# A change to a kernel

A Trainium2 kernel in Tile for eight cores. Each change is traced through the code before it is run; then its result is given, and at the end why.

## The inputs

From the reference program:

~~~python
D_MODEL = 2048
BATCH = 1
SEQ = 512
DEPTH = 1
HEAD_DIM = 64
N_HEADS_TOTAL = D_MODEL // HEAD_DIM
N_HEADS_A = N_HEADS_TOTAL // 4
N_KV_A = N_HEADS_A // 4
N_HEADS_B = N_HEADS_TOTAL // 4
N_HEADS_C = N_HEADS_TOTAL // 2
BLOCK = 128
WINDOW_A = 128
DILATED_PAIRS = ((128, 1), (512, 4), (2048, 16))
N_BUCKETS = 32
T5_MAX_DIST = 2048
D_FF = 256 * (-(-(8 * D_MODEL // 3) // 256))
CONV_WIDTH = 3
EPS = 1e-6
NEG_INF = -1e30
A_Q = N_HEADS_A * HEAD_DIM
A_KV = N_KV_A * HEAD_DIM
B_W = N_HEADS_B * HEAD_DIM
C_W = N_HEADS_C * HEAD_DIM
IN_WIDTH = A_Q + 2 * A_KV + 3 * B_W + 3 * C_W
MIX_WIDTH = A_Q + B_W + C_W
kernel_name = "hymba_style_swa_stickbreak_dilated_convffn"
_drawn_inputs = setup_float32
def setup_float32(seed: int = 0) -> dict:
    key = jax.random.key(0)
    ks = jax.random.split(key, 20)
    f32 = jnp.float32
    def nrm(k, shape, scale):
        return jax.random.normal(k, shape, f32) * scale
    return {
        "x": nrm(ks[0], (BATCH, SEQ, D_MODEL), 1.0),
        "attn_norm": 1.0 + nrm(ks[1], (DEPTH, D_MODEL), 0.02),
        "w_in": nrm(ks[2], (DEPTH, D_MODEL, IN_WIDTH), D_MODEL ** -0.5),
        "a_q_gain": 1.0 + nrm(ks[3], (DEPTH, HEAD_DIM), 0.02),
        "a_k_gain": 1.0 + nrm(ks[4], (DEPTH, HEAD_DIM), 0.02),
        "a_sinks": nrm(ks[5], (DEPTH, N_HEADS_A), 0.5),
        "c_q_gain": 1.0 + nrm(ks[6], (DEPTH, HEAD_DIM), 0.02),
        "c_k_gain": 1.0 + nrm(ks[7], (DEPTH, HEAD_DIM), 0.02),
        "rel_bias_table": nrm(ks[8], (N_BUCKETS, N_HEADS_A + N_HEADS_C), 0.5),
        "mix_out_gain": 1.0 + nrm(ks[9], (DEPTH, MIX_WIDTH), 0.02),
        "w_out": nrm(ks[10], (DEPTH, MIX_WIDTH, D_MODEL), MIX_WIDTH ** -0.5),
        "ffn_norm": 1.0 + nrm(ks[11], (DEPTH, D_MODEL), 0.02),
        "w_up": nrm(ks[12], (DEPTH, D_MODEL, 2 * D_FF), D_MODEL ** -0.5),
        "conv_w": nrm(ks[13], (DEPTH, CONV_WIDTH, 2 * D_FF), CONV_WIDTH ** -0.5),
        "conv_b": nrm(ks[14], (DEPTH, 2 * D_FF), 0.02),
        "w_down": nrm(ks[15], (DEPTH, D_FF, D_MODEL), D_FF ** -0.5),
    }
def setup_float32(seed=0):
    import zlib
    import numpy as np
    out = dict(_drawn_inputs(seed))
    spreads = {}
    factors = {'a_q_gain': 6.564,
     'a_k_gain': 8.0,
     'a_sinks': 57.318,
     'c_q_gain': 5.033,
     'c_k_gain': 5.436,
     'mix_out_gain': 3.636,
     'ffn_norm': 5.068,
     'conv_b': 5.098}
    for name, (base, spread) in spreads.items():
        noise = np.random.default_rng([zlib.crc32(name.encode()), seed]).standard_normal(out[name].shape)
        drawn = base * np.exp(spread * noise) if base else spread * noise
        out[name] = __import__('jax').numpy.asarray(drawn.astype(out[name].dtype))
    for name, factor in factors.items():
        out[name] = (out[name] * factor).astype(out[name].dtype)
    return out
def setup_inputs():
    return {k: jnp.asarray(v).astype(jnp.bfloat16) for k, v in setup_float32(0).items()}
~~~

## The kernel

This version passes the check below. Parts that the changes do not touch are left out, as marked.

~~~python
import math
import numpy as np
import ml_dtypes
import concourse.bass as bass
import concourse.tile as tile
from concourse import mybir
F32, BF, HF = mybir.dt.float32, mybir.dt.bfloat16, mybir.dt.float16
ACT = mybir.ActivationFunctionType
OP = mybir.AluOpType
GROUP = [list(range(8))]
EIGHT = ("core_a", "core_b", "hbm")
EPS = 1e-6
# ... lines 13 to 27 left out
    ind = np.zeros((128, 128))
# ... lines 29 to 49 left out
def kernel(tc, ins, outs):
# ... lines 51 to 58 left out
    with ExitStack() as top:
        pool = lambda **kw: top.enter_context(tc.tile_pool(**kw))
        cons = pool(name="cons", bufs=1)
        psum = top.enter_context(tc.psum_pool(name="psum", bufs=1))
        work = pool(name="work", bufs=3)
# ... lines 64 to 67 left out
        pa, pb, pc = bank("a", 2), bank("b", 3), bank("c", 3)
        E = mybir.EngineType
        manual = lambda: tc.manual_schedule(engines={E.PE, E.Activation, E.DVE, E.Pool})
        def behind(ins, first, cls=mybir.DependencyClass.Sync):
            tc.add_manual_dep(ins.ins, first.ins.name, mybir.DependencyInfo(cls, mybir.DependencyReason.DATA),
                              reason="order")
        long = pool(name="long", bufs=1)
        attp = tc.tile_pool(name="att", bufs=1, side="right")
        att = attp.__enter__()
# ... lines 77 to 92 left out
        def load_in(name, *segs, step=16):
            w = p1c.tile([128, 16, sum(n for _, n in segs)], BF, name=name)
            dst = 0
# ... lines 96 to 104 left out
        w_v = load_in("w_v", (4352 + pid * 128, 128), (640 + kv * 64, 64), (1792 + pid * 64, 64))
        wo = att.tile([128, 16, 256], BF, name="wo")
# ... lines 107 to 110 left out
        xres = att.tile([128, 4, 256], BF, name="xres")
        load(out=xres[:], in_=x[:, bass.ds(pid * 256, 256)].rearrange("(t p) c -> p t c", p=128))
        wuv = w_up.rearrange("(k p) c -> p k c", p=128)
        def load_up(w, dst, src, n, step=4):
            return [load(out=w[:, k:k + step, dst:dst + n], in_=wuv[:, k:k + step, bass.ds(src + pid * 704, n)])
                    for k in range(0, 16, step)]
        wu1 = long.tile([128, 16, 640], BF, name="wu1")
        load_up(wu1, 0, 0, 384)
        load_up(wu1, 384, 5632, 256)
        wu2 = long.tile([128, 16, 768], BF, name="wu2", tag="z")
        load_up(wu2, 0, 384, 320)
        c16 = cons.tile([128, 1024], HF, name="c16")
        oh = cons.tile([32, 640], BF, name="oh")
        lm = cons.tile([3, 640], F32, name="lm")
        ident, tri, ones, strict, big, flip = (c16[:, i * 128:(i + 1) * 128] for i in range(6))
        an = cons.tile([16, 128], BF, name="an")
        tab = cons.tile([32, 3], BF, name="tab")
        sm = cons.tile([36, 128], BF, name="sm")
        sink = cons.tile([128, 1], BF, name="sink")
        sinkf = cons.tile([128, 1], F32, name="sinkf")
        cv = cons.tile([8, 768], BF, name="cv")
        cbf = cons.tile([128, 384], BF, name="cbf")
        c32 = cons.tile([128, 256], F32, name="c32")
        identb, blk, ind = cbf[:, 0:128], cbf[:, 128:256], cbf[:, 256:384]
        ident32, ones32 = c32[:, 0:128], c32[:, 128:256]
# ... lines 136 to 142 stand in the diff
        qg = cons.tile([128, 2], F32, name="qg")
        colv = cons.tile([128, 6, 8], F32, name="colv")
        mixv = cons.tile([128, 4], F32, name="mixv")
        xT = p1c.tile([128, 16, 512], HF, name="xT")
        kC = att.tile([128, 512], HF, name="kC")
        qC = [att.tile([128, 512], HF, name=f"qC{h}") for h in range(2)]
        kAB = att.tile([128, 512], HF, name="kAB")
        qA = att.tile([128, 512], HF, name="qA")
# ... lines 151 to 174 stand in the diff
            nc.scalar.dma_start(out=oh[:], in_=nc.inline_tensor(ohn, "oht")[:, :])
            nc.scalar.dma_start(out=lm[:], in_=nc.inline_tensor(lmn, "lmt")[:, :])
            nc.vector.memset(sm[:], 0.0)
            nc.vector.memset(epsc[:], EPS)
            nc.vector.memset(mhalf[:], -0.5)
            nc.gpsimd.dma_start(out=an[:], in_=ins["attn_norm"][0].rearrange("(k p) -> k p", p=128))
            rb_t = ins["rel_bias_table"]
            with nc.allow_non_contiguous_dma("three columns"):
                nc.gpsimd.dma_start(out=tab[:, 0:1], in_=rb_t[:, bass.ds(pidg, 1)])
                nc.gpsimd.dma_start(out=tab[:, 1:3], in_=rb_t[:, bass.ds(8 + pidg * 2, 2)])
            for row, nm in ((32, "c_q_gain"), (33, "c_k_gain"), (34, "a_q_gain"), (35, "a_k_gain")):
                nc.gpsimd.dma_start(out=sm[row:row + 1, 0:64], in_=ins[nm][0:1, :])
            nc.gpsimd.tensor_copy(cbf[:, 0:128], ident)
            nc.gpsimd.tensor_copy(cbf[:, 128:384], c16[:, 768:1024])
            nc.gpsimd.dma_start(out=sm[0:2, :], in_=ins["ffn_norm"][0].rearrange("(k p) -> k p", p=128))
            def row_norm(t):
                ss = work.tile([128, 2], F32, name="ss", tag="w0", bufs=12)
                nc.scalar.activation(junk[:, 0:1280], xn[t][:, 0:1280], ACT.Square, accum_out=ss[:, 0:1])
                nc.vector.tensor_tensor_reduce(junk[:, 1280:2048], xn[t][:, 1280:2048], xn[t][:, 1280:2048], 1.0, 0.0,
                                               OP.mult, OP.add, ss[:, 1:2])
# ... lines 195 to 199 left out
            def turn_x(hh, kq):
                ts = slice(hh * 256, hh * 256 + 256)
# ... lines 202 to 250 left out
            class Proj:
                def __init__(self, w):
                    self.w, self.k = w, 0
                    self.ps = pa([128, 512])
                def run(self, n):
                    for k in range(self.k, self.k + n):
                        nc.tensor.matmul(self.ps[:], lhsT=self.w[:, k, :], rhs=xT[:, k, :], start=(k == 0), stop=(k == 15))
                    self.k += n
            def norm_sq(ps, rows):
                sq = work.tile([128, 512], BF, name="sq", tag="w1", bufs=8)
# ... lines 261 to 272 left out
            class Soft:
                def __init__(self, q, k, strip_h, i, lo, sinks):
                    self.n = n = (i + 1 - lo) * 128
                    self.lo, self.i, self.sinks = lo, i, sinks
                    self.strip_h = strip_h
                    s = self.s = pb([128, n])
                    nc.tensor.matmul(s[:], lhsT=q[:, i * 128:(i + 1) * 128], rhs=k[:, lo * 128:(i + 1) * 128],
                                     start=True, stop=True)
                def exps(self):
                    n, s, sinks, strip_h = self.n, self.s, self.sinks, self.strip_h
                    neg = work.tile([128, 512], F32, name="neg", tag="w2", bufs=5)
                    st = self.st = work.tile([128, 4], F32, name="st", tag="w0", bufs=12)
                    nc.vector.tensor_tensor_reduce(neg[:, 0:n], s[:], strip_h[:, 512 - n:512], 1.0, -3e38, OP.add, OP.max, st[:, 0:1])
                    if sinks:
                        nc.vector.tensor_scalar(st[:, 1:2], st[:, 0:1], sinkf[:], -1.0, OP.max, OP.mult)
                    else:
                        nc.vector.tensor_scalar(st[:, 1:2], st[:, 0:1], -1.0, None, OP.mult)
                    p = self.p = work.tile([128, 512], HF, name="p", tag="w3", bufs=4)
                    nc.scalar.activation(p[:, 0:n], neg[:, 0:n], ACT.Exp, bias=st[:, 1:2], accum_out=st[:, 2:3])
                    if sinks:
                        nc.scalar.activation(st[:, 3:4], sinkf[:], ACT.Exp, bias=st[:, 1:2])
                def scale(self):
                    st = self.st
                    if self.sinks:
                        nc.vector.tensor_tensor(st[:, 2:3], st[:, 2:3], st[:, 3:4], OP.add)
                    ri = work.tile([128, 1], F32, name="ri", tag="w0", bufs=12)
                    nc.vector.reciprocal(ri[:], st[:, 2:3])
                    fr = self.fr = work.tile([128, 128], HF, name="fr", tag="w1", bufs=8)
                    nc.vector.tensor_scalar(fr[:], flip, ri[:], None, OP.mult)
                def turn(self):
                    p, n, fr = self.p, self.n, self.fr
                    self.ps = pc([128, n])
                    for j in range(n // 128):
                        nc.tensor.matmul(self.ps[:, j * 128:(j + 1) * 128], lhsT=p[:, j * 128:(j + 1) * 128], rhs=fr[:],
                                         start=True, stop=True)
                def keep(self, act):
                    self.pt = att.tile([128, self.n], HF, name="pt", tag=f"pt{self.n}", bufs=4)
                    if act:
                        nc.scalar.activation(self.pt[:], self.ps[:], ACT.Copy)
# ... lines 312 to 351 stand in the diff
            ps = pb([128, 36], BF)
            nc.tensor.transpose(ps[:], sm[:], identb[0:36, 0:36])
            nc.vector.tensor_copy(col[:], ps[:])
            nc.vector.tensor_scalar(qg[:], col[:, 32:36:2], 0.125, None, OP.mult)
            ck = Proj(w_ck)
            ck.run(4)
            norm_out([(qC[0][0:64], 0, 64), (qC[1][64:128], 64, 128)], cq.ps, sq_q, qg[:, 0:1], 128, True)
            ck.run(12)
            sq_k = norm_sq(ck.ps, 128)
            abq = Proj(w_abq)
            abq.run(3)
            norm_out([(kC[:], 0, 128)], ck.ps, sq_k, col[:, 33:34], 128, False)
            abq.run(13)
# ... lines 365 to 373 stand in the diff
            zs, ls = {}, {}
            begin(0)
            abk.run(4)
            soft[0].exps()
            norm_out([(qA[0:64], 0, 64)], abq.ps, sq_q, qg[:, 1:2], 64, True)
            begin(1)
            nc.gpsimd.tensor_scalar(nqB[64:128], qB[64:128], -1.0, None, OP.mult)
            abk.run(4)
# ... lines 382 to 608 stand in the diff
~~~

## The check

Each version is built for the chip and then run in the instruction-level simulator with its race detector on. The run must end, and the outputs must be finite and agree with the reference within bounds. A version can fail by a data race, a semaphore race, a deadlock, NaN or inf, wrong values, a read of memory that it has not written, or a refusal by the build. The simulator fills memory that was never written with NaN and refuses most reads of bytes that still belong to an earlier tile. Tile gives a tile its slot at its first write; tiles of one tag take their slots in the order in which the code first writes them, while other ready work may be reordered; a deadlock over slots is found when the kernel is built.

## Change 1, to the kernel above

~~~diff
--- before.py
+++ after.py
@@ -136,7 +136,7 @@
         epsc = cons.tile([128, 1], F32, name="epsc")
         mhalf = cons.tile([128, 12], F32, name="mhalf")
         gan = cons.tile([128, 16], F32, name="gan")
-        strip = cons.tile([128, 3, 512], F32, name="strip")
+        strip = att.tile([128, 3, 512], F32, name="strip")
         vec = cons.tile([3, 640], F32, name="vec")
         vecd = dram.tile([3, 640], F32, name="vecd")
         col = cons.tile([128, 36], F32, name="col")
@@ -151,24 +151,20 @@
         qB = att.tile([128, 512], HF, name="qB")
         nqB = att.tile([128, 512], HF, name="nqB")
         v = att.tile([128, 4, 2, 256], HF, name="v")
-        gCt = att.tile([128, 8, 260], F32, name="gC")
-        gC = gCt[:].bitcast(BF)
-        payCt = att.tile([128, 260], F32, name="payC")
-        payC = payCt[:].bitcast(BF)
-        payABt = att.tile([128, 264], F32, name="payAB")
-        payAB = payABt[:].bitcast(BF)
-        gABt = att.tile([128, 8, 264], F32, name="gAB")
-        gAB = gABt[:].bitcast(BF)
-        junk = gABt[:, 0:4, :].bitcast(BF).rearrange("p a b -> p (a b)")
-        sqC = att.tile([128, 512], BF, name="sqC")
-        sqAB = att.tile([128, 512], BF, name="sqAB")
-        pay0 = long.tile([128, 512], BF, name="pay0")
-        pay1t = long.tile([128, 260], F32, name="pay1")
-        gX0 = long.tile([128, 8, 512], BF, name="gX0")
-        gX1t = long.tile([128, 8, 260], F32, name="gX1")
-        gX1 = gX1t[:].bitcast(BF)
-        sp = [att.tile([128, 512], HF, name=f"sp{j}") for j in range(4)]
-        aB = [att.tile([128, 512], HF, name=f"aB{j}") for j in range(4)]
+        gCt = [att.tile([128, 8, 130], F32, name=f"gC{h}") for h in range(2)]
+        gC = [g[:].bitcast(BF) for g in gCt]
+        gABt = [att.tile([128, 8, 132], F32, name=f"gAB{h}") for h in range(2)]
+        gAB = [g[:].bitcast(BF) for g in gABt]
+        payCt = [att.tile([128, 130], F32, name=f"payC{h}") for h in range(2)]
+        payABt = [att.tile([128, 132], F32, name=f"payAB{h}") for h in range(2)]
+        sq2 = [att.tile([128, 256], BF, name=f"sq2{h}") for h in range(4)]
+        payXt = [long.tile([128, 258], F32, name=f"payX{h}") for h in range(2)]
+        gXt = [long.tile([128, 8, 258], F32, name=f"gX{h}") for h in range(2)]
+        gX = [g[:].bitcast(BF) for g in gXt]
+        x1 = long.tile([128, 4, 256], F32, name="x1")
+        junk = gXt[1][:, 0:4, :].bitcast(BF).rearrange("p a b -> p (a b)")
+        sp = [[att.tile([128, 256], HF, name=f"sp{h}{j}") for j in range(4)] for h in range(2)]
+        aB = [[att.tile([128, 256], HF, name=f"aB{h}{j}") for j in range(4)] for h in range(2)]
         with manual():
             nc.scalar.dma_start(out=c16[:], in_=nc.inline_tensor(c16n, "c16t")[:, :])
             nc.scalar.preload_act_table_set("natural_log_exp_and_others")
@@ -312,40 +308,47 @@
                     else:
                         nc.vector.tensor_copy(self.pt[:], self.ps[:])
             class Values:
-                def __init__(self, c0, g, t):
-                    self.g, self.t = g, t
-                    self.ps = pa([128, 128])
+                def __init__(self, t):
+                    self.t = t
+                    self.ps = pa([128, 2, 2, 64])
                     for k in range(16):
-                        nc.tensor.matmul(self.ps[:], lhsT=xT[:, k, t * 128:(t + 1) * 128], rhs=w_v[:, k, c0:c0 + 128],
-                                         start=(k == 0), stop=(k == 15))
+                        nc.tensor.matmul(self.ps[:].rearrange("p a b c -> p (a b c)"), lhsT=xT[:, k, t * 128:(t + 1) * 128],
+                                         rhs=w_v[:, k, :], start=(k == 0), stop=(k == 15))
                 def keep(self):
-                    nc.vector.tensor_copy(v[:, self.t, self.g, 0:64], self.ps[:, 0:64])
-                    nc.scalar.activation(v[:, self.t, self.g, 192:256], self.ps[:, 64:128], ACT.Copy)
-            def stick_z(j):
-                n = 512 - 128 * j
-                z = pc([128, n])
-                nc.tensor.matmul(z[:], lhsT=kAB[:, j * 128:(j + 1) * 128], rhs=qB[:, j * 128:512], start=True, stop=True)
+                    nc.vector.tensor_copy(v[:, self.t, :, 0:64], self.ps[:, :, 0, :])
+                    nc.scalar.activation(v[:, self.t, :, 192:256], self.ps[:, :, 1, :], ACT.Copy)
+            def span(hh, j):
+                return max(hh * 256, j * 128), hh * 256 + 256
+            def stick_z(hh, j):
+                a, b = span(hh, j)
+                z = pc([128, b - a])
+                nc.tensor.matmul(z[:], lhsT=kAB[:, j * 128:(j + 1) * 128], rhs=qB[:, a:b], start=True, stop=True)
                 return z
-            def stick_l(j, z):
-                n = 512 - 128 * j
+            def stick_l(hh, j, z):
+                a, b = span(hh, j)
                 az = work.tile([128, 512], F32, name="az", tag="w2", bufs=5)
-                nc.scalar.activation(az[:, 0:n], z[:], ACT.Abs)
-                nc.scalar.activation(az[:, 0:n], az[:, 0:n], ACT.Exp, scale=-1.0)
-                nc.scalar.activation(az[:, 0:n], az[:, 0:n], ACT.Ln, bias=1.0)
+                nc.scalar.activation(az[:, 0:b - a], z[:], ACT.Abs)
+                nc.scalar.activation(az[:, 0:b - a], az[:, 0:b - a], ACT.Exp, scale=-1.0)
+                nc.scalar.activation(az[:, 0:b - a], az[:, 0:b - a], ACT.Ln, bias=1.0)
                 return az
-            def stick_sp(j, z, az):
-                n = 512 - 128 * j
-                nc.vector.scalar_tensor_tensor(sp[j][:, 0:n], z[:], 0.0, az[:, 0:n], OP.max, OP.add)
-                nc.gpsimd.tensor_tensor(sp[j][:, 0:128], sp[j][:, 0:128], strict, OP.mult)
-            def stick_e(j):
-                n = 512 - 128 * j
-                e = pb([128, n])
-                nc.tensor.matmul(e[:], lhsT=kAB[:, j * 128:(j + 1) * 128], rhs=nqB[:, j * 128:512], start=True, stop=False)
-                nc.tensor.matmul(e[:, 0:128], lhsT=ident, rhs=big, start=False, stop=False)
-                for jj in range(j + 1, 4):
-                    nc.tensor.matmul(e[:, (jj - j) * 128:n], lhsT=ones, rhs=sp[jj][:, 0:512 - 128 * jj], start=False, stop=False)
-                nc.tensor.matmul(e[:], lhsT=tri, rhs=sp[j][:, 0:n], start=False, stop=True)
-                nc.scalar.activation(aB[j][:, 0:n], e[:], ACT.Exp, scale=-1.0)
+            def stick_sp(hh, j, z, az):
+                a, b = span(hh, j)
+                o = a - hh * 256
+                nc.vector.scalar_tensor_tensor(sp[hh][j][:, o:256], z[:], 0.0, az[:, 0:b - a], OP.max, OP.add)
+                if j >= 2 * hh:
+                    nc.vector.tensor_tensor(sp[hh][j][:, o:o + 128], sp[hh][j][:, o:o + 128], strict, OP.mult)
+            def stick_e(hh, j):
+                a, b = span(hh, j)
+                o = a - hh * 256
+                e = pb([128, 256])
+                nc.tensor.matmul(e[:, o:256], lhsT=kAB[:, j * 128:(j + 1) * 128], rhs=nqB[:, a:b], start=True, stop=False)
+                if j >= 2 * hh:
+                    nc.tensor.matmul(e[:, o:o + 128], lhsT=ident, rhs=big, start=False, stop=False)
+                for jj in range(j + 1, 2 * hh + 2):
+                    oo = span(hh, jj)[0] - hh * 256
+                    nc.tensor.matmul(e[:, oo:256], lhsT=ones, rhs=sp[hh][jj][:, oo:256], start=False, stop=False)
+                nc.tensor.matmul(e[:, o:256], lhsT=tri, rhs=sp[hh][j][:, o:256], start=False, stop=True)
+                nc.scalar.activation(aB[hh][j][:, o:256], e[:, o:256], ACT.Exp, scale=-1.0)
             cq = Proj(w_cq)
             cq.run(16)
             sq_q = norm_sq(cq.ps, 128)
@@ -365,9 +368,10 @@
             nc.scalar.activation(qB[64:128], abq.ps[64:128], ACT.Copy, scale=0.125)
             sq_q = norm_sq(abq.ps, 64)
             abk = Proj(w_abk)
-            soft, start = [], [lambda i=i, h=h: Soft(qC[h], kC, strip[:, 1 + h, :], i, 0, False)
-                               for i in range(4) for h in range(2)]
-            start += [lambda i=i: Soft(qA, kAB, strip[:, 0, :], i, max(0, i - 1), True) for i in range(4)]
+            start_c = lambda i, h: lambda: Soft(qC[h], kC, strip[:, 1 + h, :], i, 0, False)
+            start_a = lambda i: lambda: Soft(qA, kAB, strip[:, 0, :], i, max(0, i - 1), True)
+            soft, start = [], [f for hh in range(2) for f in
+                               [start_c(i, h) for i in (2 * hh, 2 * hh + 1) for h in range(2)] + [start_a(2 * hh), start_a(2 * hh + 1)]]
             def begin(u):
                 if u < 12:
                     soft.append(start[u]())
@@ -382,227 +386,283 @@
             soft[1].exps()
             begin(2)
             soft[0].scale()
-            def step(u, fill, z=None, after=None):
+            sticks = [[(0, 1), (0, 0)], [], [(1, 3)], [(1, 2)], [(1, 1)], [(1, 0)]]
+            def step(u, fill, n=None, early=False):
                 soft[u].turn()
                 if u + 2 < 12:
                     soft[u + 2].exps()
+                if early:
+                    fill()
                 begin(u + 3)
                 if u + 1 < 12:
                     soft[u + 1].scale()
-                if z is not None:
-                    if z <= 3 and z >= 0:
-                        zs[z] = stick_z(z)
-                    if 0 <= z + 2 <= 3:
-                        stick_sp(z + 2, zs[z + 2], ls[z + 2])
-                    if 0 <= z + 1 <= 3:
-                        ls[z + 1] = stick_l(z + 1, zs[z + 1])
-                    if 0 <= z + 3 <= 3:
-                        stick_e(z + 3)
-                fill()
-                soft[u].keep(u % 3 != 0)
+                if n is not None:
+                    stage = lambda m: sticks[m] if 0 <= m < 6 else []
+                    for s in stage(n):
+                        zs[s] = stick_z(*s)
+                    for s in stage(n - 2):
+                        stick_sp(*s, zs[s], ls[s])
+                    for s in stage(n - 1):
+                        ls[s] = stick_l(*s, zs[s])
+                    for s in stage(n - 3):
+                        stick_e(*s)
+                if not early:
+                    fill()
+                soft[u].keep(u % 3 == 1)
             vals = []
-            def value(c0, g, t):
-                def run():
-                    vals.append(Values(c0, g, t))
-                    if len(vals) > 1:
-                        vals[-2].keep()
-                return run
+            def value(t):
+                vals.append(Values(t))
+                if len(vals) > 1:
+                    vals[-2].keep()
             step(0, lambda: abk.run(8))
             nc.scalar.activation(kAB[64:128], abk.ps[64:128], ACT.Copy)
             sq_k = norm_sq(abk.ps, 64)
-            step(1, value(0, 0, 0))
+            value(0)
             norm_out([(kAB[0:64], 0, 64)], abk.ps, sq_k, col[:, 35:36], 64, False)
-            step(2, value(0, 0, 1), 3)
-            step(3, value(0, 0, 2), 2)
-            step(4, value(0, 0, 3), 1)
-            step(5, value(128, 1, 0), 0)
-            step(6, value(128, 1, 1), -1)
-            step(7, value(128, 1, 2), -2)
-        def finish(o, pay, gain, sqt):
-            nc.scalar.activation(sqt[:], o[:], ACT.Square)
-            nc.vector.tensor_scalar(pay, o[:], gain, None, OP.mult)
-        with tc.collective(replica_groups=GROUP, shared_outs=[gCt[:], gABt[:], gX0[:], gX1t[:]], sems=4) as cc:
+            step(1, lambda: value(1), early=True)
+            step(2, lambda: None, 0)
+        def mix_c(hh):
+            o = pa([128, 256])
+            for i in (0, 1):
+                for h in range(2):
+                    for j in range(2 * hh + i + 1):
+                        nc.tensor.matmul(o[:, i * 128:(i + 1) * 128], lhsT=v[:, j, 0, h * 128:(h + 1) * 128],
+                                         rhs=soft[6 * hh + 2 * i + h].pt[:, j * 128:(j + 1) * 128], start=(h == 0 and j == 0),
+                                         stop=(h == 1 and j == 2 * hh + i))
+            return o
+        def mix_ab(hh):
+            o = pa([128, 256])
+            for i in (0, 1):
+                q = 2 * hh + i
+                for j in range(q + 1):
+                    nc.tensor.matmul(o[:, i * 128:(i + 1) * 128], lhsT=v[:, j, 1, 128:256],
+                                     rhs=aB[hh][j][:, i * 128:(i + 1) * 128], start=(j == 0), stop=False)
+                lo = max(0, q - 1)
+                for j in range(lo, q + 1):
+                    nc.tensor.matmul(o[:, i * 128:(i + 1) * 128], lhsT=v[:, j, 1, 0:128],
+                                     rhs=soft[6 * hh + 4 + i].pt[:, (j - lo) * 128:(j - lo + 1) * 128], start=False, stop=(j == q))
+            return o
+        def mixed(o, pay, gain, sq):
+            nc.scalar.activation(sq[:], o[:], ACT.Square)
+            nc.vector.tensor_scalar(pay[:, 0:128].bitcast(BF), o[:], gain, None, OP.mult)
+        def send(cc, n, dst, src, stats, sq, width):
+            if stats:
+                st = pb([128, 2, width])
+                for t in range(2):
+                    nc.tensor.matmul(st[:, t, :], lhsT=sq[:, t * 128:(t + 1) * 128],
+                                     rhs=ind[:, 0:2] if width == 2 else ind[:, 2:3], start=True, stop=True)
+                nc.scalar.activation(src[:, 128:128 + 2 * width], st[:].rearrange("p a b -> p (a b)"), ACT.Copy)
+            inc = cc.remote_dma_broadcast_einops(dst[:], src[:], remote_sem=cc.sems[n], repeat="R p f -> S p R f")
+            return inc, cc.last_trigger
+        def token_scale(name, g, n, width, act):
+            r = long.tile([128, n], F32, name=name)
+            nc.vector.tensor_reduce(r[:], g.rearrange("p r f -> p f r"), mybir.AxisListType.X, OP.add)
+            if act:
+                nc.vector.tensor_scalar(r[:], r[:], 1.0 / width, None, OP.mult)
+                nc.scalar.activation(r[:], r[:], ACT.Ln, bias=epsc[:])
+                nc.scalar.activation(r[:], r[:], ACT.Exp, scale=-0.5)
+            else:
+                nc.vector.tensor_scalar(r[:], r[:], 1.0 / width, EPS, OP.mult, OP.add)
+                nc.gpsimd.tensor_tensor(r[:], r[:], mhalf[:, 0:n], OP.pow)
+            return r
+        class Out:
+            def __init__(self, hh):
+                self.hh = hh
+                self.ssx = long.tile([128, 2], F32, name=f"ssx{hh}")
+            def c(self, act):
+                hh = self.hh
+                r = token_scale(f"rC{hh}", gCt[hh][:, :, 128:130], 2, 1024, act)
+                for t in range(2):
+                    ps = pb([128, 256])
+                    for k in range(8):
+                        nc.tensor.matmul(ps[:], lhsT=gC[hh][:, k, t * 128:(t + 1) * 128], rhs=wo[:, k, :], start=(k == 0), stop=(k == 7))
+                    nc.vector.scalar_tensor_tensor(x1[:, 2 * hh + t, :], ps[:], r[:, t:t + 1], xres[:, 2 * hh + t, :], OP.mult, OP.add)
+            def ab(self, act):
+                hh = self.hh
+                r = token_scale(f"rAB{hh}", gABt[hh][:, :, 128:132], 4, 512, act)
+                for t in range(2):
+                    ps = [pb([128, 256]), pa([128, 256])]
+                    for k in range(8):
+                        for b in range(2):
+                            nc.tensor.matmul(ps[b][:], lhsT=gAB[hh][64 * b:64 * b + 64, k, t * 128:(t + 1) * 128],
+                                             rhs=wo[64 * b:64 * b + 64, 8 + k, :], start=(k == 0), stop=(k == 7))
+                    xt = x1[:, 2 * hh + t, :]
+                    for b in range(2):
+                        nc.vector.scalar_tensor_tensor(xt, ps[b][:], r[:, 2 * t + b:2 * t + b + 1], xt, OP.mult, OP.add)
+                    jk = work.tile([128, 256], BF, name="jk", tag="w1", bufs=8)
+                    nc.scalar.activation(jk[:], xt, ACT.Square, accum_out=self.ssx[:, t:t + 1])
+            def turn(self):
+                hh = self.hh
+                ps = pb([128, 2, 256])
+                for t in range(2):
+                    for h in range(2):
+                        nc.tensor.transpose(ps[:, h, t * 128:(t + 1) * 128], x1[:, 2 * hh + t, h * 128:(h + 1) * 128], ident32)
+                nc.vector.tensor_scalar(payXt[hh][:, 0:128].bitcast(BF), ps[:, 0, :], col[:, 0:1], None, OP.mult)
+                nc.scalar.activation(payXt[hh][:, 128:256].bitcast(BF), ps[:, 1, :], ACT.Copy, scale=col[:, 1:2])
+                nc.vector.tensor_copy(payXt[hh][:, 256:258], self.ssx[:])
+        outp = [Out(0), Out(1)]
+        with tc.collective(replica_groups=GROUP, shared_outs=[gCt[0][:], gABt[0][:], gXt[0][:]], sems=3) as cc:
             with manual():
+                step(3, lambda: value(2), 1)
+                o_c = mix_c(0)
+                mixed(o_c, payCt[0], col[:, 2:3], sq2[0])
+                step(4, lambda: None, 2)
+                inc, _ = send(cc, 0, gCt[0], payCt[0], True, sq2[0], 1)
+                cc.wait_inc(cc.sems[0], inc, acquire=[gCt[0][:]])
+                step(5, lambda: value(3), 3)
                 vals[-1].keep()
-                oC = pa([128, 512])
-                def mix_c():
-                    for i in range(4):
-                        for h in range(2):
-                            for j in range(i + 1):
-                                nc.tensor.matmul(oC[:, i * 128:(i + 1) * 128], lhsT=v[:, j, 0, h * 128:(h + 1) * 128],
-                                                 rhs=soft[2 * i + h].pt[:, j * 128:(j + 1) * 128], start=(h == 0 and j == 0),
-                                                 stop=(h == 1 and j == i))
-                step(8, mix_c, -3)
-                finish(oC, payC[:, 0:512], col[:, 2:3], sqC)
-                value(128, 1, 3)()
-                stat = pc([128, 4])
-                for t in range(4):
-                    nc.tensor.matmul(stat[:, t:t + 1], lhsT=sqC[:, t * 128:(t + 1) * 128], rhs=ind[:, 2:3], start=True, stop=True)
-                nc.vector.tensor_copy(payCt[:, 256:260], stat[:])
-                incC = cc.remote_dma_broadcast_einops(gCt[:], payCt[:], remote_sem=cc.sems[0], repeat="R p f -> S p R f")
-                step(9, lambda: None)
-                vals[-1].keep()
-                oAB = pa([128, 512])
-                def mix_ab(i):
-                    lo = max(0, i - 1)
-                    for j in range(i + 1):
-                        nc.tensor.matmul(oAB[:, i * 128:(i + 1) * 128], lhsT=v[:, j, 1, 128:256],
-                                         rhs=aB[j][:, (i - j) * 128:(i - j + 1) * 128], start=(j == 0), stop=False)
-                    for j in range(lo, i + 1):
-                        nc.tensor.matmul(oAB[:, i * 128:(i + 1) * 128], lhsT=v[:, j, 1, 0:128],
-                                         rhs=soft[8 + i].pt[:, (j - lo) * 128:(j - lo + 1) * 128], start=False, stop=(j == i))
-                step(10, lambda: mix_ab(0))
-                step(11, lambda: mix_ab(1))
-                mix_ab(2)
-                mix_ab(3)
-                finish(oAB, payAB[:, 0:512], col[:, 3:4], sqAB)
-                stat = pb([128, 4, 2])
-                for t in range(4):
-                    nc.tensor.matmul(stat[:, t, :], lhsT=sqAB[:, t * 128:(t + 1) * 128], rhs=ind[:, 0:2], start=True, stop=True)
-                nc.vector.tensor_copy(payABt[:, 256:264], stat[:].rearrange("p a b -> p (a b)"))
-                incA = cc.remote_dma_broadcast_einops(gABt[:], payABt[:], remote_sem=cc.sems[1], repeat="R p f -> S p R f")
-                trigAB = cc.last_trigger
+                o_ab = mix_ab(0)
+                mixed(o_ab, payABt[0], col[:, 3:4], sq2[1])
+                step(6, lambda: None, 4)
+                inc, trig = send(cc, 1, gABt[0], payABt[0], True, sq2[1], 2)
+                cc.wait_inc(cc.sems[1], inc, acquire=[gABt[0][:]])
                 ps = pb([128, 6, 8], BF)
                 for t in range(6):
                     nc.tensor.transpose(ps[:, t, :], cv[:, t * 128:(t + 1) * 128], identb[0:8, 0:8])
                 nc.vector.tensor_copy(colv[:], ps[:])
-                nc.vector.tensor_copy(mixv[0:64], colv[0:64, 5, 0:8:2])
-                nc.vector.tensor_copy(mixv[64:128], colv[64:128, 5, 1:8:2])
-            cc.wait_inc(cc.sems[0], incC, acquire=[gCt[:]])
-            cc.wait_inc(cc.sems[1], incA, acquire=[gABt[:]])
+                nc.gpsimd.tensor_copy(mixv[0:64], colv[0:64, 5, 0:8:2])
+                nc.gpsimd.tensor_copy(mixv[64:128], colv[64:128, 5, 1:8:2])
+                step(7, lambda: None, 5)
+                outp[0].c(True)
+                step(8, lambda: None, 6)
+                outp[0].ab(True)
+                step(9, lambda: None, 7)
+                outp[0].turn()
+                inc, trigX = send(cc, 2, gXt[0], payXt[0], False, None, 0)
+                cc.wait_inc(cc.sems[2], inc, acquire=[gXt[0][:]])
+                step(10, lambda: None, 8)
             for l in load_up(wu2, 384, 5632 + 256, 384) + load_up(wu2, 320, 5632 + 640, 64, step=16):
-                behind(l, trigAB)
-            def token_scale(name, g, n, width):
-                r = long.tile([128, n], F32, name=name)
-                nc.vector.tensor_reduce(r[:], g.rearrange("p r f -> p f r"), mybir.AxisListType.X, OP.add)
-                nc.vector.tensor_scalar(r[:], r[:], 1.0 / width, EPS, OP.mult, OP.add)
-                nc.gpsimd.tensor_tensor(r[:], r[:], mhalf[:, 0:n], OP.pow)
-                return r
-            x1 = long.tile([128, 4, 256], F32, name="x1")
-            ssx = long.tile([128, 4, 2], F32, name="ssx")
-            rC = token_scale("rC", gCt[:, :, 256:260], 4, 1024)
-            for t in range(4):
-                ts = slice(t * 128, (t + 1) * 128)
-                ps = pa([128, 256])
-                for r in range(8):
-                    nc.tensor.matmul(ps[:], lhsT=gC[:, r, ts], rhs=wo[:, r, :], start=(r == 0), stop=(r == 7))
-                nc.vector.scalar_tensor_tensor(x1[:, t, :], ps[:], rC[:, t:t + 1], xres[:, t, :], OP.mult, OP.add)
-            rAB = token_scale("rAB", gABt[:, :, 256:264], 8, 512)
-            for h in range(2):
-                hs = slice(h * 128, (h + 1) * 128)
-                pT = pc([128, 512])
-                for t in range(4):
-                    ts = slice(t * 128, (t + 1) * 128)
-                    pA = pa([128, 128])
-                    pB = pb([128, 128])
-                    for r in range(8):
-                        nc.tensor.matmul(pA[:], lhsT=gAB[0:64, r, ts], rhs=wo[0:64, 8 + r, hs], start=(r == 0), stop=(r == 7))
-                        nc.tensor.matmul(pB[:], lhsT=gAB[64:128, r, ts], rhs=wo[64:128, 8 + r, hs], start=(r == 0), stop=(r == 7))
-                    xt = x1[:, t, hs]
-                    nc.vector.scalar_tensor_tensor(xt, pA[:], rAB[:, 2 * t:2 * t + 1], xt, OP.mult, OP.add)
-                    nc.vector.scalar_tensor_tensor(xt, pB[:], rAB[:, 2 * t + 1:2 * t + 2], xt, OP.mult, OP.add)
-                    jk = work.tile([128, 128], BF, name="jk", tag="w1", bufs=8)
-                    nc.scalar.activation(jk[:], xt, ACT.Square, accum_out=ssx[:, t, h:h + 1])
-                    nc.tensor.transpose(pT[:, ts], xt, ident32)
-                if h == 0:
-                    nc.vector.tensor_scalar(pay0[:], pT[:], col[:, 0:1], None, OP.mult)
-                    inc = cc.remote_dma_broadcast_einops(gX0[:], pay0[:], remote_sem=cc.sems[2], repeat="R p f -> S p R f")
-                    cc.wait_inc(cc.sems[2], inc, acquire=[gX0[:]])
-                else:
-                    nc.vector.tensor_scalar(pay1t[:, 0:256].bitcast(BF), pT[:], col[:, 1:2], None, OP.mult)
-                    last_sq = nc.vector.tensor_tensor(pay1t[:, 256:260], ssx[:, :, 0], ssx[:, :, 1], OP.add)
-                    inc = cc.remote_dma_broadcast_einops(gX1t[:], pay1t[:], remote_sem=cc.sems[3], repeat="R p f -> S p R f")
-                    trigX = cc.last_trigger
-                    cc.wait_inc(cc.sems[3], inc, acquire=[gX1t[:]])
+                behind(l, trig)
         p1.__exit__(None, None, None)
         late = pool(name="late", bufs=1)
-        wd = late.tile([128, 8, 6, 256], BF, name="wd")
+        gact = [[late.tile([128, 8, 256 if t < 5 else 128], BF, name=f"gact0{t}", tag=f"ga{t}") for t in range(6)]]
+        U = late.tile([128, 11, 516], BF, name="U")
+        r2b = late.tile([128, 512], F32, name="r2b")
+        gate_w = lambda t: (lambda k: wu1[:, k, t * 128:(t + 1) * 128]) if t < 3 else \
+            (lambda k: wu2[:, k, (t - 3) * 128:(t - 2) * 128])
+        up_w = lambda t: (lambda k: wu1[:, k, 384 + t * 128:512 + t * 128]) if t < 2 else \
+            (lambda k: wu2[:, k, 384 + (t - 2) * 128:512 + (t - 2) * 128])
+        tiles = [f for t in range(5) for f in ((gate_w(t), lambda i, t=t: colv[:, t, 2 * i:2 * i + 1]),
+                                               (up_w(t), lambda i, t=t: colv[:, t, 2 * i + 1:2 * i + 2]))]
+        tiles.append((lambda k: wu2[:, k, 256:384], lambda i: mixv[:, i:i + 1]))
+        turns = [0]
+        def up(hh, m):
+            turns[0] += 1
+            ps = (pa if turns[0] % 5 < 2 else pb)([128, 256])
+            for k in range(16):
+                nc.tensor.matmul(ps[:], lhsT=tiles[m][0](k), rhs=gX[hh][:, k // 2, (k % 2) * 256:(k % 2) * 256 + 256],
+                                 start=(k == 0), stop=(k == 15))
+            return ps
+        def row_scale(hh, act):
+            r = token_scale(f"r2{hh}", gXt[hh][:, :, 256:258], 2, 2048, act)
+            ps = pc([128, 256])
+            for t in range(2):
+                dg = work.tile([128, 128], F32, name="dg", tag="w1", bufs=8)
+                nc.vector.tensor_scalar(dg[:], ident32, r[:, t:t + 1], None, OP.mult)
+                nc.tensor.matmul(ps[:, t * 128:(t + 1) * 128], lhsT=ones32, rhs=dg[:], start=True, stop=True)
+            nc.vector.tensor_copy(r2b[:, hh * 256:hh * 256 + 256], ps[:])
+        def conv(hh, m, ps):
+            tap = tiles[m][1]
+            o = 4 + hh * 256
+            nc.vector.tensor_tensor(U[:, m, o:o + 256], ps[:], r2b[:, o - 4:o + 252], OP.mult)
+            c = work.tile([128, 256], BF, name="c", tag="w1", bufs=8)
+            nc.scalar.activation(c[:], U[:, m, o:o + 256], ACT.Identity, bias=tap(3), scale=tap(2))
+            nc.vector.scalar_tensor_tensor(c[:], U[:, m, o - 1:o + 255], tap(1), c[:], OP.mult, OP.add)
+            nc.vector.scalar_tensor_tensor(c[:], U[:, m, o - 2:o + 254], tap(0), c[:], OP.mult, OP.add)
+            return c
+        gates = {}
+        def act_piece(cc, n0, hh, m, c):
+            t = m // 2
+            if m % 2 == 0 and m < 10:
+                s = gates[hh] = work.tile([128, 256], BF, name="s", tag="w1", bufs=8)
+                nc.scalar.activation(s[:], c[:], ACT.Silu)
+                return
+            if m < 10:
+                a = work.tile([128, 256], BF, name="a", tag="w1", bufs=8)
+                nc.vector.tensor_tensor(a[:], gates[hh][:], c[:], OP.mult)
+            else:
+                s = work.tile([128, 256], BF, name="s", tag="w1", bufs=8)
+                nc.scalar.activation(s[64:128], c[0:64], ACT.Silu)
+                a = work.tile([128, 128], BF, name="a5", tag="w1", bufs=8)
+                for b in range(2):
+                    nc.vector.tensor_tensor(a[64 * b:64 * b + 64], s[64:128, b * 128:b * 128 + 128],
+                                            c[64:128, b * 128:b * 128 + 128], OP.mult)
+            g = gact[hh][t]
+            inc = cc.remote_dma_broadcast_einops(g[:], a[:], remote_sem=cc.sems[n0 + t], repeat="R p f -> S p R f")
+            cc.wait_inc(cc.sems[n0 + t], inc, acquire=[g[:]])
+        with tc.collective(replica_groups=GROUP, shared_outs=[gCt[1][:], gABt[1][:], gXt[1][:]] + [g[:] for g in gact[0]], sems=9) as cc:
+            with manual():
+                o_c = mix_c(1)
+                mixed(o_c, payCt[1], col[:, 2:3], sq2[2])
+                step(11, lambda: None)
+                inc, _ = send(cc, 0, gCt[1], payCt[1], True, sq2[2], 1)
+                cc.wait_inc(cc.sems[0], inc, acquire=[gCt[1][:]])
+                row_scale(0, True)
+                nc.scalar.preload_act_table_set("silu_and_others")
+                nc.gpsimd.memset(U[:, :, 0:4], 0.0)
+                o_ab = mix_ab(1)
+                mixed(o_ab, payABt[1], col[:, 3:4], sq2[3])
+                ps = up(0, 0)
+                inc, _ = send(cc, 1, gABt[1], payABt[1], True, sq2[3], 2)
+                cc.wait_inc(cc.sems[1], inc, acquire=[gABt[1][:]])
+                for m in range(11):
+                    nxt = up(0, m + 1) if m < 10 else None
+                    act_piece(cc, 3, 0, m, conv(0, m, ps))
+                    ps = nxt
+                    if m == 1:
+                        outp[1].c(False)
+                    if m == 2:
+                        outp[1].ab(False)
+                    if m == 3:
+                        outp[1].turn()
+                        inc, trigX = send(cc, 2, gXt[1], payXt[1], False, None, 0)
+                        cc.wait_inc(cc.sems[2], inc, acquire=[gXt[1][:]])
+                    if m == 8:
+                        row_scale(1, False)
+        attp.__exit__(None, None, None)
+        ffn = pool(name="ffn", bufs=1, side="right")
+        gact.append([ffn.tile([128, 8, 256 if t < 5 else 128], BF, name=f"gact1{t}") for t in range(6)])
+        wd = ffn.tile([128, 8, 6, 256], BF, name="wd")
         wdv = ins["w_down"][0].rearrange("(r q) c -> r q c", r=8)
         loads = []
         for r in range(8):
             loads.append(nc.sync.dma_start(out=wd[:, r, 0:5, :], in_=wdv[r, 0:640, :].rearrange("(t p) c -> p t c", p=128)))
         for b in (0, 64):
             loads.append(nc.sync.dma_start(out=wd[b:b + 64, :, 5, :], in_=wdv[:, 640:704, :].rearrange("r p c -> p r c")))
-        for l in loads:
-            behind(l, trigX)
-        attp.__exit__(None, None, None)
-        ffn = pool(name="ffn", bufs=1, side="right")
-        set_silu = nc.scalar.preload_act_table_set("silu_and_others")
-        tc.add_manual_dep(set_silu.ins, last_sq.ins.name, mybir.DependencyInfo(
-            mybir.DependencyClass.Sync, mybir.DependencyReason.DATA), reason="after the last of the other functions")
-        r2 = token_scale("r2", gX1t[:, :, 256:260], 4, 2048)
-        r2ps = pb([128, 512])
-        for t in range(4):
-            dg = work.tile([128, 128], F32, name="dg", tag="w1", bufs=8)
-            nc.vector.tensor_scalar(dg[:], ident32, r2[:, t:t + 1], None, OP.mult)
-            nc.tensor.matmul(r2ps[:, t * 128:(t + 1) * 128], lhsT=ones32, rhs=dg[:], start=True, stop=True)
-        r2b = ffn.tile([128, 512], F32, name="r2b")
-        nc.vector.tensor_copy(r2b[:], r2ps[:])
-        acts = [ffn.tile([128, 512], BF, name=f"act{t}") for t in range(5)]
-        act5 = ffn.tile([128, 256], BF, name="act5")
-        gact = [ffn.tile([128, 8, 512], BF, name=f"gact{t}") for t in range(5)]
-        gact5 = ffn.tile([128, 8, 256], BF, name="gact5")
-        gate_w = lambda t: (lambda k: wu1[:, k, t * 128:(t + 1) * 128]) if t < 3 else \
-            (lambda k: wu2[:, k, (t - 3) * 128:(t - 2) * 128])
-        up_w = lambda t: (lambda k: wu1[:, k, 384 + t * 128:512 + t * 128]) if t < 2 else \
-            (lambda k: wu2[:, k, 384 + (t - 2) * 128:512 + (t - 2) * 128])
-        turn = [0]
-        def up(wcol):
-            turn[0] += 1
-            ps = (pa, pa, pb, pc)[turn[0] % 4]([128, 512])
-            for h in range(2):
-                for r in range(8):
-                    nc.tensor.matmul(ps[:], lhsT=wcol(2 * r + h), rhs=(gX1 if h else gX0)[:, r, 0:512],
-                                     start=(h == 0 and r == 0), stop=(h == 1 and r == 7))
-            return ps
-        def conv(ps, tap):
-            u = work.tile([128, 516], BF, name="u", tag="w1", bufs=8)
-            nc.gpsimd.memset(u[:, 0:4], 0.0)
-            nc.vector.tensor_tensor(u[:, 4:516], ps[:], r2b[:], OP.mult)
-            c = work.tile([128, 512], BF, name="c", tag="w1", bufs=8)
-            nc.scalar.activation(c[:], u[:, 4:516], ACT.Identity, bias=tap(3), scale=tap(2))
-            nc.vector.scalar_tensor_tensor(c[:], u[:, 3:515], tap(1), c[:], OP.mult, OP.add)
-            nc.vector.scalar_tensor_tensor(c[:], u[:, 2:514], tap(0), c[:], OP.mult, OP.add)
-            return c
-        with tc.collective(replica_groups=GROUP, shared_outs=[g[:] for g in gact] + [gact5[:]], sems=6) as cc:
-            for t in range(5):
-                g = conv(up(gate_w(t)), lambda i: colv[:, t, 2 * i:2 * i + 1])
-                w = conv(up(up_w(t)), lambda i: colv[:, t, 2 * i + 1:2 * i + 2])
-                s = work.tile([128, 512], BF, name="s", tag="w1", bufs=8)
-                nc.scalar.activation(s[:], g[:], ACT.Silu)
-                nc.vector.tensor_tensor(acts[t][:], s[:], w[:], OP.mult)
-                inc = cc.remote_dma_broadcast_einops(gact[t][:], acts[t][:], remote_sem=cc.sems[t], repeat="R p f -> S p R f")
-                cc.wait_inc(cc.sems[t], inc, acquire=[gact[t][:]])
-            g = conv(up(lambda k: wu2[:, k, 256:384]), lambda i: mixv[:, i:i + 1])
-            s = work.tile([128, 512], BF, name="s", tag="w1", bufs=8)
-            nc.scalar.activation(s[64:128], g[0:64], ACT.Silu)
-            for hh in range(2):
-                hs = slice(hh * 256, hh * 256 + 256)
-                nc.vector.tensor_tensor(act5[hh * 64:hh * 64 + 64], s[64:128, hs], g[64:128, hs], OP.mult)
-            inc = cc.remote_dma_broadcast_einops(gact5[:], act5[:], remote_sem=cc.sems[5], repeat="R p f -> S p R f")
-            cc.wait_inc(cc.sems[5], inc, acquire=[gact5[:]])
+        behind(loads[0], trigX)
+        for i in range(2, len(loads)):
+            behind(loads[i], loads[i - 2])
         fin = ffn.tile([128, 4, 256], BF, name="fin")
-        gfin = [ffn.tile([128, 8, 256], BF, name=f"gfin{t}", tag=f"gfin{t}") for t in range(4)]
-        pd = [(pb if t < 2 else pc)([128, 256]) for t in range(4)]
-        def down(tt, t, first):
-            for r in range(8):
-                nc.tensor.matmul(pd[t][:], lhsT=gact[tt][:, r, t * 128:(t + 1) * 128], rhs=wd[:, r, tt, :],
-                                 start=(first and r == 0), stop=False)
-        for tt in range(3):
-            for t in range(4):
-                down(tt, t, tt == 0)
-        with tc.collective(replica_groups=GROUP, shared_outs=[g[:] for g in gfin], sems=4) as cc:
-            for pair in ((0, 2), (1, 3)):
-                for t in pair:
-                    down(3, t, False)
-                    down(4, t, False)
-                for r in range(8):
-                    for t in pair:
-                        b = t // 2 * 64
-                        nc.tensor.matmul(pd[t][:], lhsT=gact5[b:b + 64, r, (t % 2) * 128:(t % 2) * 128 + 128],
-                                         rhs=wd[b:b + 64, r, 5, :], start=False, stop=(r == 7))
-                for t in pair:
-                    nc.vector.tensor_tensor(fin[:, t, :], pd[t][:], x1[:, t, :], OP.add)
-                    inc = cc.remote_dma_broadcast_einops(gfin[t][:], fin[:, t, :], remote_sem=cc.sems[t], repeat="R p f -> S p R f")
-                    cc.wait_inc(cc.sems[t], inc, acquire=[gfin[t][:]])
-                    nc.scalar.dma_start(out=out[0, t * 128:(t + 1) * 128, :], in_=gfin[t][:].rearrange("p a b -> p (a b)"))
+        gfin = [ffn.tile([128, 8, 256], BF, name=f"gfin{t}") for t in range(2)]
+        with tc.collective(replica_groups=GROUP, shared_outs=[g[:] for g in gact[1] + gfin], sems=8) as cc:
+            with manual():
+                ps = up(1, 0)
+                for m in range(11):
+                    nxt = up(1, m + 1) if m < 10 else None
+                    act_piece(cc, 0, 1, m, conv(1, m, ps))
+                    ps = nxt
+                def down(hh, fin_sems):
+                    pd = [pc([128, 256]) for _ in range(2)]
+                    for r in range(8):
+                        for t in range(2):
+                            nc.tensor.matmul(pd[t][:], lhsT=gact[hh][5][64 * t:64 * t + 64, r, :],
+                                             rhs=wd[64 * t:64 * t + 64, r, 5, :], start=(r == 0), stop=False)
+                    for t in range(2):
+                        for tt in range(5):
+                            for r in range(8):
+                                nc.tensor.matmul(pd[t][:], lhsT=gact[hh][tt][:, r, t * 128:(t + 1) * 128], rhs=wd[:, r, tt, :],
+                                                 start=False, stop=(tt == 4 and r == 7))
+                        ti = 2 * hh + t
+                        nc.vector.tensor_tensor(fin[:, ti, :], pd[t][:], x1[:, ti, :], OP.add)
+                        yield ti
+                def gather(cc, n, ti):
+                    inc = cc.remote_dma_broadcast_einops(gfin[ti][:], fin[:, ti, :], remote_sem=cc.sems[n], repeat="R p f -> S p R f")
+                    cc.wait_inc(cc.sems[n], inc, acquire=[gfin[ti][:]])
+                    nc.sync.dma_start(out=out[0, ti * 128:(ti + 1) * 128, :], in_=gfin[ti][:].rearrange("p a b -> p (a b)"))
+                for ti in down(0, 6):
+                    gather(cc, 6 + ti, ti)
+        gfin += [late.tile([128, 8, 256], BF, name=f"gfin{t}", tag=f"ga{t}") for t in (2, 3)]
+        with tc.collective(replica_groups=GROUP, shared_outs=[g[:] for g in gfin[2:]], sems=2) as cc:
+            with manual():
+                for ti in down(1, 0):
+                    gather(cc, ti - 2, ti)
~~~

### Trace

1. The hunks, in order.
 - `strip` moves from `cons` to `att`.
 - `gC`, `gAB`, the payloads, `sq`, `sp` and `aB` become per-half tiles in `att`. `payX`, `gX` and `x1` are in `long`, and `junk` now lies in `gXt[1]`.
 - `Values` makes all 256 columns at once, and the `stick_*` functions work on a (half, j) pair.
 - The Soft order becomes per half, and `step` gets a new stick pipeline.
 - New helpers include `mixed`, `send`, `Out`, `row_scale` and `act_piece`; `mix_c`, `mix_ab`, `token_scale`, `up` and `conv` are rewritten.
 - There are four collectives with 3, 9, 8 and 2 semaphores. `late` holds `gact0`, `U` and `r2b`. `ffn` holds `gact1`, `wd`, `fin` and `gfin`. `gfin2` and `gfin3` reuse tags `ga2` and `ga3`.

2. Space. In `att`, gC is 8320 bytes before and 2·8·130·4 = 8320 after; gAB is 8448 both ways. The squares are 2048 both ways, and sp plus aB are 8192 both ways. Only strip's 6144 bytes move, and `cons` loses them. `long` held 1024+1040+8192+8320+4096; it now holds 2064+16512+4096, the same 22672.
 `late` is 5·4096+2048 + 11352 + 2048 = 35928 bytes in place of p1c, whose visible xT (16384), w_v (8192) and four projections (about 16384) already exceed it.
 `ffn` is 22528+24576+2048+8192 = 57344 bytes. `att` has wo 8192, xres 2048, v 4096, pt 4·2560 = 10240, the operand tiles and those above, which is more. Space does not grow.

3. Soft order. u=0,1 are C0 (n=128), 2,3 are C1 (256), 4 is A0 (128), 5 is A1 (256), 6,7 are C2 (384), 8,9 are C3 (512), and 10,11 are A2 and A3 (256). Does `pt256` with four buffers block its fifth tile? A3's `keep` is in `step(11)`, and the first holder, soft[2], was last read by `mix_c(0)`, far earlier. Does A0 read `kAB` too early? `begin(4)` stands in `step(1)`, and `norm_out([(kAB[0:64]...` now stands before that step. `kAB[64:128]` is copied before it too. Both halves are written first.

4. Stick pipeline. z is at n, l at n+1, sp at n+2, e at n+3. (0,1) and (0,0) get z in step 2, l in step 3, sp in step 4 and e in step 5. `mix_ab(0)` follows step 5. (1,0) is index 5, so e comes at n=8, step 10; `mix_ab(1)` comes after step 11.
 Columns: span(1,3) is (384,512), o=128, so sp and aB hold only 128:256. `mix_ab(1)` with i=0, q=2 reads j=0..2 at 0:128, where o=0. With i=1 it reads j=0..3 at 128:256. span(0,1) gives o=128, and i=0 of half 0 reads only j=0. In `stick_e(1,0)`, jj runs 1,2,3 with oo 0,0,128. Every column read has been written, and the diagonal mask applies exactly for j>=2hh.

5. Can the three `pc` banks lock? Step 2 holds turn(2), z01, z00. Step 3's turn waits for keep(2), an earlier DVE copy. In step 4, turn(4) takes the bank freed by keep(3), and z(1,3) then needs a fourth bank. It waits for `stick_sp(0,1)`, a DVE instruction written after it. DVE reaches that through exps(6) and scale(5), which need soft 6's scores (begun in step 3) and soft 5's results, none behind z(1,3) on TensorE. The logs were made in step 3. The wait is finite. Step 6 repeats this with z(1,1) behind sp(1,3), also free of a cycle.

6. `pa` has two banks. value(1) needs the bank of abk or of value(0); abk's last reader, `norm_out`, precedes it. Value(2) meets val1 only. `mix_c(0)` meets val2 and reads v for t=0,1, both kept. value(3) meets val2 and a drained o_c. Its `keep` stands before `mix_ab(0)`.
 In `pb`, soft s(u+3) holds one bank over a step; `Out.c` and `Out.ab` use the others, and their consumers stand earlier or alongside. In the up loop at most one `nxt` is held while `Out(1)` asks for pb or pa tiles. No bank is needed twice.

7. Matmul groups. In each o tile the i=0 group ends before i=1 starts in the same bank. The Trainium skill's PSUM page says the first matmul clears bits, not data, over the bank, so a finished group survives. In `Out.ab` and in `down`, interleaved row-tile groups (partitions 0 and 64) go to different banks: `[pb, pa]` and two `pc` tiles. That same page forbids two row tiles of one tiling mode writing one bank × quadrant at the same time, and here none share.

8. Payload layout. payC is 130 words: 0:128 as bf16 is 256 tokens, and 128:130 are the statistics (2·1). payAB uses 128:132. payX uses 0:128, 128:256 and 256:258. The readers `gCt[:, :, 128:130]`, `128:132` and `256:258` match. `up` reads block k at core k//2, half k%2, the old `wcol(2 * r + h)`. Sums over eight cores are divided by 1024, 512 and 2048 as before.

9. Convolution. `U` has 516 columns, with 0:4 zeroed. Half 0 writes 4:260. Half 1 writes 260:516 and reads from 258, bytes left by half 0 for the same m. r2b at `o - 4:o + 252` is 0:256 or 256:512, each written by its `row_scale`. For m=10 the inputs `s[64:128]` and `c[64:128]` start in one quadrant, as the Trainium skill's VectorE page asks. a5 puts token block b on partitions 64b, and `down` reads `gact[hh][5][64t:...]` against `wd[64t:...]`. The token blocks agree.

10. Semaphores. Collective 2 uses 0,1,2 and 3+t up to 8, of nine. Collective 3 uses 0..5 and 6+ti, of eight. Collective 4 uses ti-2. Each gets one broadcast and one wait. Could the in-order waits form a cycle across cores? Each core sends on an index before it waits on it, in one common order, so the slowest core can always send.

11. Reused bytes. `junk` in gXt[1] is last used by the row norms, and gXt[1] is a shared output of collective 2 only. gact0 lies over p1, whose last visible use, value(3), is in collective 1. gfin2 and gfin3 take slots of gact0[2] and [3], read by `down(0, 6)` in collective 3, and are declared in collective 4. ffn lies over att, whose last readers `Out(1)` and `send` precede `attp.__exit__`. Tile tracks these tiles, and `wd` loads need no hand order; `behind` only adds to it.

12. Engine legality. The mask multiply moves to VectorE on SBUF halves. GpSimd's new mixv copies read colv in SBUF, not PSUM. Statistics leave PSUM through ScalarE. The last Exp (soft 11 in step 9, stick in step 10) and Ln (row_scale(0)) stand before the Silu preload; later scales use pow on GpSimd. The fp32 transposes fill one 2 KiB bank.

13. Weighing. Hidden lines that might name a removed buffer cannot be judged. No printed line shows a fault. The riskiest new access is the remote write of gfin2 and gfin3 into the gact0 slots, closed by the shared tag and by opening collective 4 after `down(0, 6)`. Next is the fourth `pc` request in step 4, closed by `stick_sp` not depending on it. The forecast is that the version passes.

Verdict before the run: it passes the check (chance of passing: 76 in 100).

### Result

The version passed the check.

## Why change 1 passed

A near version read memory that it had not written, or went out of bounds:

~~~text
concourse.bass_interp.WorkerFailure: Worker process crashed during simulation: 1 (exit code 1), 2 (exit code 1), 3 (exit code 1), 4 (exit code 1), 5 (exit code 1), 6 (exit code 1), 7 (exit code 1), 8 (exit code 1)
Worker 1 raised RuntimeError: Attempt to read data for sbuf tensor kAB_184 (id: 40) accessed memory that's partially uninitialized
(The other workers' errors are in this exception's `raised`, and on stderr.)
~~~

From that version to this one (the hunks that bear on the fault; one other is left out):

~~~diff
--- before.py
+++ after.py
@@ -414,7 +418,8 @@
             nc.scalar.activation(kAB[64:128], abk.ps[64:128], ACT.Copy)
             sq_k = norm_sq(abk.ps, 64)
-            step(1, lambda: value(0))
+            value(0)
             norm_out([(kAB[0:64], 0, 64)], abk.ps, sq_k, col[:, 35:36], 64, False)
-            step(2, lambda: value(1), 0)
+            step(1, lambda: value(1), early=True)
+            step(2, lambda: None, 0)
         def mix_c(hh):
             o = pa([128, 256])
@@ -477,12 +482,12 @@
                 r = token_scale(f"rAB{hh}", gABt[hh][:, :, 128:132], 4, 512, act)
                 for t in range(2):
-                    ps = pb([128, 2, 256])
+                    ps = [pb([128, 256]), pa([128, 256])]
                     for k in range(8):
                         for b in range(2):
-                            nc.tensor.matmul(ps[:, b, :], lhsT=gAB[hh][64 * b:64 * b + 64, k, t * 128:(t + 1) * 128],
+                            nc.tensor.matmul(ps[b][:], lhsT=gAB[hh][64 * b:64 * b + 64, k, t * 128:(t + 1) * 128],
                                              rhs=wo[64 * b:64 * b + 64, 8 + k, :], start=(k == 0), stop=(k == 7))
                     xt = x1[:, 2 * hh + t, :]
                     for b in range(2):
-                        nc.vector.scalar_tensor_tensor(xt, ps[:, b, :], r[:, 2 * t + b:2 * t + b + 1], xt, OP.mult, OP.add)
+                        nc.vector.scalar_tensor_tensor(xt, ps[b][:], r[:, 2 * t + b:2 * t + b + 1], xt, OP.mult, OP.add)
                     jk = work.tile([128, 256], BF, name="jk", tag="w1", bufs=8)
                     nc.scalar.activation(jk[:], xt, ACT.Square, accum_out=self.ssx[:, t:t + 1])
~~~

The place most easily broken is the first read of `kAB`. `start_a` builds Soft 4 with `k=kAB`, and `begin(u + 3)` inside `step(1, ...)` issues its matmul over all 128 partitions, since `k[:, lo * 128:(i + 1) * 128]` takes every partition. Rows 64:128 come from `nc.scalar.activation(kAB[64:128], ...)`, rows 0:64 from `norm_out([(kAB[0:64], 0, 64)], ...)`. Here `norm_out` stands before `step(1, ...)`, so both halves are written first.

In the near version `step(1, lambda: value(0))` stood before that `norm_out`. Soft 4 then read `kAB` with one half written, which fits "sbuf tensor kAB_184 ... partially uninitialized"; the message names the tensor, not the reader, but no other visible read of `kAB` stands before that `norm_out`. The deciding rule comes from the code and the message: a read written ahead of its write in program order gets no dependency on that write.

The same diff also split the `Out.ab` output, `ps[:, b, :]` of one `pb([128, 2, 256])`, into two tiles. By the PSUM skill page, matmuls from two row tiles of one tiling mode that write one bank × quadrant at the same time, as here with no wait between them, collide, and the second group's `first_mm` clears the first group's bits while that group is still open. No message shows that fault; that version stopped earlier.

On a chip. No chip run of this version is shown, and a pass in the simulator leaves that open.

The trace in hindsight. The forecast was right. Step 3 decided it, on `begin(4)` and the moved `norm_out`; step 7 closed the second risk with `[pb, pa]`. False: step 10's "in-order waits". Each semaphore does get one broadcast and one `cc.wait_inc`, but that call executes nothing and holds no engine; this core's later reads and writes of the acquired buffers wait. Also false: step 12 places the last Exp in steps 9 and 10. `row_scale(0, True)` runs an Exp after its Ln, in `token_scale`; it still stands before the Silu preload, so the conclusion holds. Step 11's "last visible use, value(3)" and step 2's p1c sum rest partly on left-out lines. Step 5's doubt about the `pc` banks is settled by the pass, as the build found no slot cycle.

To carry over. When a software pipeline is re-sequenced, list for each lookahead call, such as `begin(u + 3)`, which partition ranges of its operands are already written at that point in program order.
